# A change to a kernel

A Trainium2 kernel in raw Bass. Each change is traced through the code before it is run; then its result is given, and at the end why.

## The inputs

From the reference program:

~~~python
D_MODEL = 1024
BATCH = 1
SEQ = 512
DEPTH = 2
CHUNK = 64
N_MIXERS = 2
RWKV_HEAD = 64
RWKV_HEADS = D_MODEL // RWKV_HEAD
DECAY_LORA = 64
AAA_LORA = 64
MV_LORA = 32
GATE_LORA = 160
GN_EPS = 64e-5
CONV_WIDTH = 31
FFN_CONV_WIDTH = 3
D_FF = 2816
MEM_TOKENS = 256
XATTN_HEADS = 4
XATTN_HEAD_DIM = D_MODEL // XATTN_HEADS
NORM_EPS = 1e-6
LN_EPS = 1e-5
DEPTH_2 = 1
Q_BLOCK = 128
GLA_HEADS = 4
GLA_DK = 64
GLA_DV = 128
GLA_LOWRANK = 16
GLA_TAU = 16.0
FOX_HEADS = 8
FOX_HD = 64
CONV_W = 3
EPS = 1e-6
GLA_WIDTH = GLA_HEADS * GLA_DV
FOX_WIDTH = FOX_HEADS * FOX_HD
IN_SPLITS = (GLA_HEADS * GLA_DK, GLA_HEADS * GLA_DK, GLA_WIDTH, GLA_WIDTH, GLA_LOWRANK,
             FOX_WIDTH, FOX_WIDTH, FOX_WIDTH, FOX_HEADS, D_MODEL, D_MODEL)
IN_COLS = sum(IN_SPLITS)
IN_OFFSETS = tuple(int(v) for v in np.cumsum(IN_SPLITS)[:-1])
_drawn_inputs = setup_inputs
def setup_inputs(seed=0):
    out = dict(first_inputs(seed))
    for name, value in second_inputs(seed + 1).items():
        if name != "x":
            out[name + "_2"] = value
    return out
def setup_inputs(seed=0):
    import zlib
    import numpy as np
    out = dict(_drawn_inputs(seed))
    spreads = {}
    factors = {'mem_norm_g': 4.211,
     'norm_xattn_g': 6.365,
     'rwkv_w1': 2.908,
     'rwkv_w2': 2.832,
     'rwkv_ln_b': 3.326,
     'conv_b_in': 4.234,
     'conv_ln_b': 4.352,
     'conv_b_out': 2.736,
     'norm_mix_g_2': 3.566,
     'gla_alpha_b_2': 3.462,
     'gla_out_norm_g_2': 8.0,
     'fox_q_norm_g_2': 8.0,
     'fox_k_norm_g_2': 8.0,
     'gate_b_2': 3.801,
     'norm_ffn_g_2': 12.033,
     'conv_b_2': 16.646,
     'norm_final_g_2': 7.821}
    for name, (base, spread) in spreads.items():
        noise = np.random.default_rng([zlib.crc32(name.encode()), seed]).standard_normal(out[name].shape)
        drawn = base * np.exp(spread * noise) if base else spread * noise
        out[name] = __import__('jax').numpy.asarray(drawn.astype(out[name].dtype))
    for name, factor in factors.items():
        out[name] = (out[name] * factor).astype(out[name].dtype)
    return out
~~~

## The kernel

This version passes the check below. Parts that the changes do not touch are left out, as marked.

~~~python
from contextlib import ExitStack
import numpy as np
import concourse.bass as bass
from concourse import mybir
F32 = mybir.dt.float32
F32R = mybir.dt.float32r
ALU = mybir.AluOpType
ACT = mybir.ActivationFunctionType
AX = mybir.AxisListType
P = 128
D = 1024
KT = D // P
T = 512
# ... lines 14 to 16 left out
BLOCKS = 8
SLOTS = 4
CH = 64
NCH = T // CH
# ... lines 21 to 57 left out
def constants():
# ... lines 59 to 62 left out
    common = np.concatenate([f(s == t), np.ones((P, P), np.float32), f(same64)], 1)
# ... lines 64 to 69 left out
    scan = np.broadcast_to(f(np.arange(T) % CH != 0)[None, :], (P, T))
# ... lines 71 to 83 left out
    return {
        "c_common": common,
# ... lines 86 to 106 left out
class Plan:
    def __init__(self):
        self.total, self.first = {}, {}
    def take(self, stage, **counts):
        for what, n in counts.items():
            self.first[stage, what] = self.total.get(what, 0)
            self.total[what] = self.first[stage, what] + n
# ... lines 114 to 116 left out
    def __call__(self, stage, what):
        return self.first[stage, what]
def build_program(nc, dram):
# ... lines 120 to 173 left out
    with ctx:
        cursor = [2048]
        def size(shape):
            return 4 * int(np.prod(shape[1:]))
        def at(name, shape, dtype, offset):
            assert offset + size(shape) <= nc.sbuf_usable_end, (name, offset)
            return nc.alloc_sbuf_tensor_at(name, shape, dtype, offset=offset)
        def place(name, shape, dtype=F32):
            t = at(name, shape, dtype, cursor[0])
            cursor[0] += (size(shape) + 31) // 32 * 32
# ... lines 184 to 195 left out
        common = place("common", [P, 3 * P])
# ... lines 197 to 205 left out
        ident, ones, blk64 = (common[:, j * P:(j + 1) * P] for j in range(3))
# ... lines 207 to 214 left out
        seq = {n: place("seq_" + n, [P, 16, 4, CH]) for n in "wakr"}
        v_at = cursor[0]
        seq["v"] = place("seq_v", [P, 16, 4, CH])
# ... lines 218 to 233 left out
        def core(name, shape):
            r = next(r for r in room if r[0] + size(shape) <= r[1])
            r[0] += size(shape)
            return at("core_" + name, shape, F32, r[0] - size(shape))
        def both(name, shape):
            return [core(name + str(j), shape) for j in range(2)]
        TMA = core("tma", [P, 4, 384])
        TZ = core("tz", [P, 4, 256])
        TBK = both("tbk", [P, 4, 256])
        AR = both("ar", [P, 4, 192])
        BE = both("be", [P, 4, 192])
        c_core = core("consts", [P, CONST_COLS["c_core"]])
        BB, KB, VB = (core(n, [P, 4, P]) for n in ("bb", "kb", "vb"))
        XX, UU, SS = (core(n, [P, 4, P]) for n in ("x", "u", "s"))
        VT, AD, ND, T1, AO32, AO64 = (both(n, [P, 4, P]) for n in ("vt", "ad", "nd", "t1", "ao32", "ao64"))
        CC = both("c", [P, 4, CH])
# ... lines 250 to 318 left out
        psum = ctx.enter_context(nc.psum_tensor("psum", [P, 8, T], F32))
        bank = [psum[:, i, :] for i in range(8)]
# ... lines 321 to 373 left out
        PPE = numbered("AC", "N", "BE", "T")
        PV, PA = {"load": 1, "AC": 2, "N": 4, "BE": 6}, {"load": 1, "V": 2, "T": 4}
# ... lines 376 to 384 left out
        def _(sp):
            for j in range(4):
                sp.dma_start(xt[:, 2 * j:2 * j + 2, 1:T + 1], dram["x"][:, 2 * j:2 * j + 2, :]).then_inc(x_in[j], 16)
                if j == 1:
                    sp.dma_start(par[:, :], dram["par"]).then_inc(par_in, 16)
            sp.dma_start(common[:, :], dram["c_common"]).then_inc(common_in, 16)
            sp.dma_start(selk[:, :, :], dram["c_prep"].rearrange("p (k h) -> p k h", k=4)).then_inc(selk_in, 16)
            with sp.Fori(0, UNITS // SLOTS) as i:
                for s in range(SLOTS):
                    sp.wait_ge(split_done, i * SLOTS + s + 1)
                    sp.dma_start(raw[:, s, :], dram["weights"][i * SLOTS + s]).then_inc(raw_in[s], 16)
        @block.gpsimd
        def _(pool):
            pool.sem_inc(split_done, UC)
            with pool.Fori(0, UNITS // SLOTS) as i:
                for s in range(SLOTS):
                    pool.wait_ge(split_hi, i * SLOTS + s + 1)
                    pool.tensor_tensor(wl[:, s, :], raw[:, s, :], wh[:, s, :].bitcast(F32),
                                       ALU.subtract).then_inc(split_done, 1)
        @block.tensor
        def _(pe):
            pe.sem_inc(units_used, UC)
            pe.sem_inc(sq_used, SC)
            pe.sem_inc(core_pe, NCPE)
            pe.sem_inc(bonus_mm, SC)
            def product(out, slot, b, hi, lo, start, stop):
                w_h, w_l = wh[:, slot, b * P:(b + 1) * P], wl[:, slot, b * P:(b + 1) * P]
                pe.matmul(out, w_h, hi, start=start, stop=False)
                pe.matmul(out, w_h, lo, start=False, stop=False)
                return pe.matmul(out, w_l, hi, start=False, stop=stop)
            def split_unit(u):
                pe.wait_ge(split_done, u + 1 + UC)
            def free_bank(t):
                pe.wait_ge(evacuated, t + 1)
            def part(stage, k):
                pe.wait_ge(lo_ready, plan(stage, "split") + k + 1 + SC)
            def dense(stage, source, hi, lo, n=T, units=None, skip=0, also=None):
                u0, t0 = UNIT0[stage] + skip, plan(stage, "tile") + skip
                with pe.Fori(0, (units or dict(STREAM)[stage]) // SLOTS) as i:
                    for s in range(SLOTS):
                        split_unit(i * SLOTS + (u0 + s))
                        free_bank(i * SLOTS + (t0 + s))
                        for k in range(KT):
                            if s == 0:
                                part(source, k)
                            mm = product(bank[(t0 + s) % 4][:, 0:n], (u0 + s) % SLOTS, k,
                                         hi[:, k, 0:n], lo[:, k, 0:n], k == 0, k == KT - 1)
                        mm.then_inc(units_used, 1)
                        if also:
                            also(i, s)
            def tile(stage, j, source, hi, lo):
                u, t = UNIT0[stage] + j, plan(stage, "tile") + j
                split_unit(u)
                free_bank(t)
                for k in range(KT):
                    part(source, k)
                    ins = product(bank[t % 4][:, :], u % SLOTS, k, hi[:, k, :], lo[:, k, :], k == 0, k == KT - 1)
                ins.then_inc(units_used, 1)
            def norm_total(stage):
                pe.wait_ge(sq_used, plan(stage, "sq") + KT + SC)
                pe.matmul(bank[4][:, :], ones, rstd[:, :], start=True, stop=True).then_inc(sum_mm, 1)
            def down(stage, source, hi, lo):
                u0, t0 = UNIT0[stage], plan(stage, "tile")
                with pe.Fori(0, 2) as i:
                    for s in range(4):
                        free_bank(i * 4 + (t0 + s))
                        for k in range(FT):
                            j = 3 * s + k // BLOCKS
                            if k % BLOCKS == 0:
                                split_unit(i * 12 + (u0 + j))
                            if s == 0:
                                part(source, k)
                            mm = product(bank[(t0 + s) % 4][:, :], (u0 + j) % SLOTS, k % BLOCKS,
                                         hi[:, k, :], lo[:, k, :], k == 0, k == FT - 1)
                            if k % BLOCKS == BLOCKS - 1 or k == FT - 1:
                                mm.then_inc(units_used, 1)
            def norm_sum(stage, n=T):
                for k in range(KT):
                    pe.wait_ge(sq_ready, plan(stage, "sq") + k + 1)
                    pe.matmul(bank[4][:, 0:n], ones, sq[:, k % 2, 0:n], start=(k == 0),
                              stop=(k == KT - 1)).then_inc(sq_used, 1)
            pe.wait_ge(common_in, 16)
            norm_total("norm0")
            split_unit(0)
            for j, m in enumerate("wa"):
                free_bank(j)
                for k in range(KT):
                    part("mix" + m, k)
                    mm = product(bank[j][:, :], 0, k, mixh[j][:, k, :], mixl[j][:, k, :], k == 0, k == KT - 1)
                mm.then_inc(units_used if j else tile_full, 1)
            for j in range(2):
                split_unit(1 + j)
                free_bank(2 + j)
                for k in range(KT):
                    part("mixg", k)
                    mm = product(bank[2 + j][:, :], 1 + j, k, mixh[0][:, k, :], mixl[0][:, k, :],
                                 k == 0, k == KT - 1)
                mm.then_inc(units_used, 1)
            part("mid", 0)
            for stage in ("w2", "a2"):
                u, t0 = UNIT0[stage], plan(stage, "tile")
                split_unit(u)
                for j in range(KT):
                    free_bank(t0 + j)
                    product(bank[(t0 + j) % 4][:, :], u % SLOTS, j, midh[:, :], midl[:, :], True, True)\
                        .then_inc(units_used if j == KT - 1 else tile_full, 1)
            dense("k", "mixk", mixh[1], mixl[1])
            dense("r", "mixr", mixh[0], mixl[0], units=4)
            pe.wait_ge(selk_in, 16)
            def knorm_sum(i, s):
                for j in (2 * s, 2 * s + 1):
                    pe.wait_ge(sq_ready, plan("knorm", "sq") + j + 1)
                    pe.matmul(psum[0:8, 4 + j // 4, :], selk[:, j % 4, :], sq[:, j % 2, :], start=(j % 4 == 0),
                              stop=(j % 4 == 3)).then_inc(sq_used, 1)
            dense("r", "mixr", mixh[0], mixl[0], units=4, skip=4, also=knorm_sum)
            for j in range(KT):
                tile("v", j, "mixv", mixh[1], mixl[1])
                if j % 2 == 0:
                    pe.wait_ge(rn_ready, 1)
                    pe.wait_ge(bsel_in, 16)
                    for n in (j, j + 1):
                        if n >= 2:
                            pe.wait_ge(kk_ready, n - 1)
                        pe.matmul(bank[4 + n % 2][:, :], bsel[0:8, n % 4, :], bonus[0:8, n // 4, :], start=True,
                                  stop=True).then_inc(bsel_mm, 1)
                else:
                    for n in (j - 1, j):
                        pe.wait_ge(scan_ready, n + 1)
                        pe.matmul(psum[0:8, 6 + n // 4, :], selk[:, n % 4, :], sq[:, n % 2, :], start=(n % 4 == 0),
# ... lines 514 to 519 stand in the diff
                    pe.wait_ge(core_v, count(r, NCV, NCV + CV[what] + g))
                def seen_a(what, g):
                    pe.wait_ge(core_a, count(r, NCA, NCA + CA[what] + g))
                def each(step, count_=True):
                    for g in range(2):
                        for j, q in enumerate((2 * g, 2 * g + 1)):
# ... lines 526 to 533 stand in the diff
                    return mm(b[:, j * 256 + P:j * 256 + 256], ND[c][:, q, :], AD[c][:, q, :])
                def s3(o, g, j, q):
                    if j == 0:
                        seen_a("M2", g)
                    b = bank[o + n]
                    mm(b[:, j * 256:j * 256 + P], TMA[:, q, 256:384], T1[c][:, q, :])
                    mm(b[:, j * 256 + P:j * 256 + 256], TMA[:, q, 256:384], TMA[:, q, P:256])
                    return mm(bank[o + 2][:, j * P:(j + 1) * P], TMA[:, q, P:256], TMA[:, q, 256:384])
                def s4(o, g, j, q):
                    if j == 0:
                        seen_v("T2", g)
                        seen_a("M4", g)
                    b = bank[o + c]
                    mm(b[:, j * 256:j * 256 + P], TMA[:, q, 256:384], TMA[:, q, 0:P])
                    return mm(b[:, j * 256 + P:j * 256 + 256], TMA[:, q, P:256], TMA[:, q, 256:384])
                def s5(o, g, j, q):
                    if j == 0:
                        seen_v("T3", g)
                        seen_a("M8", g)
                    return mm(bank[o + n][:, j * P:(j + 1) * P], TMA[:, q, 256:384], TMA[:, q, 0:P])
# ... lines 554 to 560 stand in the diff
                        seen_a("TT", g)
                    b = bank[o + c]
                    mm(b[:, j * 256:j * 256 + P], TZ[:, q, 0:P], TZ[:, q, P:256])
                    return mm(b[:, j * 256 + P:j * 256 + 256], TZ[:, q, P:256], TZ[:, q, 0:P])
                def s8(o, g, j, q):
                    if j == 0:
                        seen_v("TZ", g)
                    return mm(bank[o + n][:, j * P:(j + 1) * P], AO64[c][:, q, :], TMA[:, q, 0:P])
                def sx(o, g, j, q):
                    x_ = bank[o + 2][:, j * P:(j + 1) * P]
                    mm(x_, AR[c][:, q, 0:P], SS[:, q, :], stop=False)
                    return mm(x_, BE[c][:, q, 0:P], VT[c][:, q, :], start=False)
                def s9(o, g, j, q):
                    if j == 0:
                        seen_a("Z", g)
                    return mm(bank[o + c][:, j * P:(j + 1) * P], TZ[:, q, 0:P], TZ[:, q, P:256])
                def su(o, g, j, q):
                    if j == 0:
                        seen_v("T64", g)
                        seen_a("X", g)
                    return mm(bank[o + n][:, j * P:(j + 1) * P], TMA[:, q, 0:P], XX[:, q, :])
                def y_d(o, j):
                    return bank[o + 2][:, j * CH:(j + 1) * CH], bank[o + c][:, j * P:(j + 1) * P]
                def sy(o, g, j, q):
                    y, d = y_d(o, j)
                    mm(y, SS[:, q, :], AR[c][:, q, P:192], start=(j == 0), stop=False)
                    mm(y, VT[c][:, q, :], BE[c][:, q, P:192], start=False, stop=False)
                    return mm(d, TBK[c][:, q, P:256], VT[c][:, q, :], start=(j == 0), stop=False)
                def sz(o, g, j, q):
                    if j == 0:
                        seen_a("U", g)
                    y, d = y_d(o, j)
                    mm(y, UU[:, q, :], CC[c][:, q, :], start=False, stop=(j == 1))
                    return mm(d, TBK[c][:, q, 0:P], UU[:, q, :], start=False, stop=(j == 1))
                pe.wait_ge(pro_v, count(r, NPV, NPV))
                pe.wait_ge(pro_a, count(r, NPA, NPA))
                each(s2)
                pe.wait_ge(core_v, count(r, NCV, NCV))
                pe.wait_ge(core_a, count(r, NCA, NCA))
                def more(what, *groups):
                    if not last:
                        prepare(r, 1, what, groups)
                each(s3)
                each(s4)
                more("AC", 0)
                each(s5)
                more("AC", 1)
                each(s6)
                more("N", 0)
                each(s7)
                more("N", 1)
                each(s8)
                more("BE", 0)
                each(sx)
                more("BE", 1)
                each(s9)
                more("T", 0, 1)
                each(su)
                each(sy, False)
                each(sz)
            def prepare(r, ahead, what, groups=(0, 1)):
                c = (parity(r) + ahead) % 2
                def ready(sem_, per, n):
                    pe.wait_ge(sem_, count(r, per, ahead * per + n))
                for g in groups:
                    b = bank[4 * g + 3]
                    if what == "AC":
                        ready(pro_v, NPV, PV["load"])
                        ready(pro_a, NPA, PA["load"])
                    elif what == "N":
                        ready(pro_v, NPV, PV["AC"] + g)
                    elif what == "BE":
                        ready(pro_a, NPA, PA["V"] + g)
# ... lines 634 to 656 stand in the diff
            for j in range(KT):
                u, t = UNIT0["g2"] + j // 4, plan("g2", "tile") + j
                part("gmid", 1)
                if j % 4 == 0:
                    split_unit(u)
                free_bank(t)
                for b in range(2):
                    mm_ = product(bank[t % 4][:, :], u % SLOTS, 2 * (j % 4) + b, gmidh[:, b, :], gmidl[:, b, :],
                                  b == 0, b == 1)
                mm_.then_inc(units_used if j % 4 == 3 else tile_full, 1)
            pe.wait_ge(cpost_in, 16)
            pe.wait_ge(evacuated, plan("g2", "tile") + 8 + UC)
            for k in range(KT + 2):
                if k < KT:
                    half, q = divmod(k, 4)
                    if k >= 2:
                        pe.wait_ge(post_v, k - 1)
                    pe.matmul(bank[k % 2][:, :], blk64, seq["r"][:, 8 * half:8 * half + 8, q, :], start=True, stop=True)
                    pe.matmul(bank[6 + k % 2][:, :], c_post[0:8, q, :], bonus[0:8, half, :],
                              start=True, stop=True).then_inc(mean_pe, 1)
                if k >= 2:
                    n = k - 2
                    pe.wait_ge(post_sq, n + 1)
                    if n >= 4:
                        pe.wait_ge(post_ln, n - 3)
                    pe.matmul(bank[2 + n % 4][:, :], blk64, sq[:, n % 2, :], start=True, stop=True).then_inc(var_pe, 1)
            pe.wait_ge(post_ln, KT)
            dense("o", "post", acth, actl, units=4)
            norm_sum("norm_mem0", MEM)
            dense("o", "post", acth, actl, units=4, skip=4)
            def values_by_token(l):
                for mt in range(2):
                    for c in range(2):
                        for j in range(4):
                            ins = pe.transpose(bank[4 + 2 * mt + c][:, j * P:(j + 1) * P],
                                               vals[:, 4 * c + j, mt * P:(mt + 1) * P], ident)
                        ins.then_inc(vt_mm, 1)
            def memory_side():
                dense("kv0", "norm_mem0", memh, meml, n=MEM, units=4)
                norm_sum("norm_x0")
                dense("kv0", "norm_mem0", memh, meml, n=MEM, units=12, skip=4)
                pe.wait_ge(rstd_ready, plan("norm_x0", "rstd") + 1)
                pe.wait_ge(evacuated, plan("kv0", "tile") + 16 + UC)
                values_by_token(0)
            def attention(l):
                def scores(h):
                    for tt in range(4):
                        for k in range(2):
                            ins = pe.matmul(bank[4 + tt // 2][:, (tt % 2) * MEM:(tt % 2 + 1) * MEM],
                                            query[:, 2 * h + k, tt * P:(tt + 1) * P], keys[:, 2 * h + k, :],
                                            start=(k == 0), stop=(k == 1))
                    ins.then_inc(sc_mm, 1)
                dense(f"q{l}", f"norm_x{l}", acth, actl, units=4)
                pe.wait_ge(vt_ready, 4 * (l + 1))
                pe.wait_ge(evacuated, plan(f"q{l}", "tile") + 2 + UC)
                scores(0)
                dense(f"q{l}", f"norm_x{l}", acth, actl, units=4, skip=4)
                pe.wait_ge(evacuated, plan(f"q{l}", "tile") + 8 + UC)
                pe.wait_ge(p_exp, 4 * l + 1)
                scores(1)
                for h in range(4):
                    n = 4 * l + h
                    pe.wait_ge(p_ready, n + 1)
                    if h:
                        pe.wait_ge(pt_v, n)
                        pe.wait_ge(pt_a, n)
                    for mt in range(2):
                        for tt in range(4):
                            ins = pe.transpose(bank[6 + mt][:, tt * P:(tt + 1) * P],
                                               prob[:, h % 2, tt, mt * P:(mt + 1) * P], ident)
                    ins.then_inc(pt_mm, 1)
                    if h < 2:
                        pe.wait_ge(p_exp, n + 2)
                        scores(h + 2)
                    pe.wait_ge(pt_v, n + 1)
                    pe.wait_ge(pt_a, n + 1)
                    for dt in range(2):
                        t = plan(f"heads{l}", "tile") + 2 * h + dt
                        free_bank(t)
                        for mt in range(2):
# ... lines 737 to 748 left out
            def convolution():
# ... lines 750 to 773 left out
                for k in range(KT):
                    pe.wait_ge(u_ready, k + 1)
                    ins = pe.matmul(bank[5][:, :], ones, ub[:, k, :], start=(k == 0), stop=(k == KT - 1))
# ... lines 777 to 784 left out
            def hybrid():
# ... lines 786 to 788 left out
                pe.matmul(bank[4][:, :], ones, acc_x[:, :], start=True, stop=True)
                pe.matmul(bank[5][:, :], ones, acc_y[:, :], start=True, stop=True).then_inc(sum_mm, 1)
# ... lines 791 to 795 left out
                for j in range(8):
# ... lines 797 to 799 left out
                    for k in range(4):
                        ins = pe.transpose(bank[4 + tt][:, k * P:(k + 1) * P],
                                           (gv if j < 4 else fv)[:, k, tt * P:(tt + 1) * P], ident)
# ... lines 803 to 812 left out
                def chunk_kv(c):
                    if c >= 4:
                        pe.wait_ge(kv_ready, c - 3)
                    r = slice(64 * (c % 2), 64 * (c % 2) + 64)
# ... lines 817 to 825 left out
                def gla_scores(h):
                    r, p = slice(64 * (h % 2), 64 * (h % 2) + 64), h // 2
                    if h >= 2:
                        pe.wait_ge(gla_scale, h - 1)
                    for tt in range(4):
                        t_ = slice(tt * P, (tt + 1) * P)
                        ins = pe.matmul(bank[4 + h % 2][:, t_], gqk[r, 2 + p, t_], gqk[r, p, t_], start=True, stop=True)
                    ins.then_inc(gs_mm, 1)
                def gla_head(h):
                    r, p = slice(64 * (h % 2), 64 * (h % 2) + 64), h // 2
# ... lines 836 to 842 left out
                    for c in range(1, NCH):
                        ins = pe.matmul(o[:, c * CH:(c + 1) * CH], states[r, c - 1, p, :],
                                        gqk[r, p, c * CH:(c + 1) * CH], start=False, stop=(c == NCH - 1))
                    ins.then_inc(go_mm, 1)
                def gla_sum(h):
                    pe.wait_ge(sq_ready, plan("gla", "sq") + h + 1)
                    pe.matmul(bank[4 + h % 2][:, :], ones, sq[:, h % 2, :], start=True, stop=True).then_inc(sq_used, 1)
# ... lines 850 to 853 left out
                for b in range(2):
                    for tt in range(2):
                        for p in range(2):
                            ins = pe.transpose(bank[6 + b][:, tt * 256 + p * P:tt * 256 + (p + 1) * P],
                                               gqk[:, 2 + p, (2 * b + tt) * P:(2 * b + tt + 1) * P], ident)
# ... lines 859 to 883 left out
                def fox_scores(h):
                    r, p = slice(64 * (h % 2), 64 * (h % 2) + 64), h // 2
                    for qt in range(4):
# ... lines 887 to 891 left out
                        ins = pe.matmul(bank[b][:, o + qt * P:o + n], ident, fmask, start=False, stop=True)
# ... lines 893 to 901 left out
                for h in range(8):
# ... lines 903 to 907 left out
                    for kt in range(4):
                        for qt in range(kt, 4):
                            b, o = ((0, 0), (1, 0), (2, 0), (2, 256))[kt]
                            ins = pe.transpose(bank[b][:, o + (qt - kt) * P:o + (qt - kt + 1) * P],
                                               fp[:, h % 2, FOX_OFF[qt] + kt * P:FOX_OFF[qt] + (kt + 1) * P], ident)
# ... lines 913 to 927 left out
                with pe.Fori(0, 2) as i:
# ... lines 929 to 951 left out
        def _(act):
# ... lines 953 to 970 left out
            def square(stage, source, n=T, ready=None):
                with act.Fori(0, KT // 2) as i:
# ... lines 973 to 988 left out
            def high_part(stage, to, n=T, count=KT, before=None, then=None):
# ... lines 990 to 992 left out
                with act.Fori(0, count // 2) as i:
# ... lines 994 to 1002 left out
            def tile_seq(name, rounds=2):
                u0, t0 = UNIT0[name], plan(name, "tile")
                with act.Fori(0, rounds) as i:
                    for s in range(4):
                        act.wait_ge(units_used, i * 4 + (u0 + s + 1 + UC))
                        hold()
                        act.activation(seq[name][:, bass.ds(i * 8, 8), s, :],
                                       bank_of(t0 + s)[:, :].rearrange("p (c t) -> p c t", t=CH),
                                       ACT.Identity).then_inc(evacuated, 1)
                        weight_high(u0 + s + SLOTS, i)
            def deltas(stage, buf, per, bias=None, skip=0, count=8):
                t0, x0 = plan(stage, "tile"), plan(stage, "x") + skip
                with act.Fori(0, count // 4) as i:
# ... lines 1016 to 1022 left out
            def deltas_normed(stage, buf, per, norm, gain=None, split=True, bias=None):
# ... lines 1024 to 1050 left out
                else:
                    with act.Fori(0, 2) as i:
# ... lines 1053 to 1066 left out
            with act.Fori(0, KT) as k:
# ... lines 1068 to 1091 left out
            for n in range(4):
# ... lines 1093 to 1096 left out
                for j in range(4 * (n % 2), 4 * (n % 2) + 4):
# ... lines 1098 to 1102 left out
                    act.activation(seq[to][:, 8 * half:8 * half + 8, q, :],
                                   bank_of(plan(stage, "tile") + j)[:, :].rearrange("p (c t) -> p c t", t=CH),
# ... lines 1105 to 1115 left out
            for s in range(4):
                for j in (2 * s, 2 * s + 1):
                    act.wait_ge(sq_used, plan("knorm", "sq") + j + 1)
                    act.activation(sq[:, j % 2, :].rearrange("p (c t) -> p c t", t=CH),
# ... lines 1120 to 1122 left out
                act.activation(seq["r"][:, 8:16, s, :], bank[s].rearrange("p (c t) -> p c t", t=CH),
# ... lines 1124 to 1129 left out
            for p in range(4):
                for j in (2 * p, 2 * p + 1):
                    act.wait_ge(units_used, UNIT0["v"] + j + 1 + UC)
                    act.activation(seq["v"][:, 8 * (j // 4):8 * (j // 4) + 8, j % 4, :],
                                   bank[j % 4].rearrange("p (c t) -> p c t", t=CH), ACT.Identity).then_inc(evacuated, 1)
# ... lines 1135 to 1148 left out
            def core_load(r, ahead):
# ... lines 1150 to 1154 left out
                for h in range(2):
                    p = slice(64 * h, 64 * h + 64)
                    act.activation(BB[p, :, p], seq["a"][p, it, :, :], ACT.Identity)
                    act.activation(VB[p, :, p], seq["v"][p, it, :, :], ACT.Identity)
                act.activation(AR[c][:, :, P:192], seq["r"][:, it, :, :], ACT.Identity).then_inc(pro_a, 1)
            def core_prepared(r, ahead, what, groups=(0, 1)):
                c = (parity(r) + ahead) % 2
                for g in groups:
                    b = bank[4 * g + 3]
                    if what == "V":
# ... lines 1165 to 1170 left out
            def core_round(r, last=False):
                c, n = parity(r), 1 - parity(r)
                def pe_step(what, g):
                    act.wait_ge(core_pe, count(r, NCPE, NCPE + CPE[what] + g))
                for g in range(2):
                    pe_step("M2", g)
                    act.activation(TMA[:, 2 * g:2 * g + 2, P:384], two(bank[4 * g + c]), ACT.Identity).then_inc(core_a, 1)
                for g in range(2):
                    pe_step("M4", g)
                    act.activation(TMA[:, 2 * g:2 * g + 2, P:256], two(bank[4 * g + n])[:, :, P:256], ACT.Identity)
                    act.activation(TMA[:, 2 * g:2 * g + 2, 256:384], two(bank[4 * g + 2][:, 0:256]),
                                   ACT.Identity).then_inc(core_a, 1)
                if not last:
                    core_load(r, 1)
                for g in range(2):
                    pe_step("M8", g)
                    act.activation(TMA[:, 2 * g:2 * g + 2, 256:384], two(bank[4 * g + c])[:, :, P:256],
                                   ACT.Identity).then_inc(core_a, 1)
                for g in range(2):
                    pe_step("TT", g)
                    act.activation(TZ[:, 2 * g:2 * g + 2, :], two(bank[4 * g + 2]), ACT.Identity).then_inc(core_a, 1)
                if not last:
                    core_prepared(r, 1, "V", [0])
                for what, to, b in (("Z", TZ[:, :, P:256], n), ("X", XX, 2)):
                    for g in range(2):
                        pe_step(what, g)
                        act.activation(to[:, 2 * g:2 * g + 2, :], two(bank[4 * g + b][:, 0:256]),
                                       ACT.Identity).then_inc(core_a, 1)
                    if what == "Z" and not last:
                        core_prepared(r, 1, "V", [1])
                if not last:
                    core_prepared(r, 1, "T")
                for g in range(2):
                    pe_step("U", g)
                    act.activation(UU[:, 2 * g:2 * g + 2, :], two(bank[4 * g + n][:, 0:256]),
                                   ACT.Identity).then_inc(core_a, 1)
                for g in range(2):
                    pe_step("Y", g)
                    hold()
                    act.activation(seq["r"][:, index(r), 2 * g:2 * g + 2, :], two(bank[4 * g + 2][:, 0:P]),
                                   ACT.Identity).then_inc(core_a, 1)
# ... lines 1212 to 1215 left out
            with act.Fori(0, 7) as i:
                core_round((i, 0))
                core_round((i, 1))
            core_round(14)
            core_round(15, last=True)
# ... lines 1221 to 1236 left out
            def post_ln_(k):
                act.wait_ge(var_pe, k + 1)
                act.activation(grs[:, k, :], bank[2 + k % 4][:, :], ACT.Ln, bias=b_gn, scale=1.0 / CH).then_inc(post_ln, 1)
            for k in range(KT):
# ... lines 1241 to 1244 left out
                act.activation(sq[:, k % 2, :].rearrange("p (c t) -> p c t", t=CH),
# ... lines 1246 to 1265 left out
            def evac(stage, to, func=ACT.Identity, n=T, count=None, skip=0, bias=None):
                u0, t0 = UNIT0[stage] + skip, plan(stage, "tile") + skip
                with act.Fori(0, (count or dict(STREAM)[stage]) // 4) as i:
# ... lines 1269 to 1319 left out
            def ffn(l):
# ... lines 1321 to 1324 left out
                with act.Fori(0, FT // 2) as i:
# ... lines 1326 to 1340 left out
            def convolution():
# ... lines 1342 to 1345 left out
                def gated(first, rounds):
                    u0, t0 = UNIT0["cin"] + 4 * first, plan("cin", "tile")
                    with act.Fori(0, rounds) as i:
# ... lines 1349 to 1364 left out
                def diagonals(k0, first=0):
                    for s in range(2):
                        for j in range(PETAPS):
                            ins = act.activation(diag[s][:, j, :], ident, ACT.Identity,
# ... lines 1369 to 1391 left out
                with act.Fori(0, KT // 2) as i:
# ... lines 1393 to 1409 left out
            def hybrid():
# ... lines 1411 to 1442 left out
                act.activation(le[:, :, :], le[:, :, :], ACT.Ln, bias=ones[:, 0:1]).then_inc(log_ready, 1)
# ... lines 1444 to 1521 left out
                for h in range(8):
# ... lines 1523 to 1527 left out
                    r, p = slice(64 * (h % 2), 64 * (h % 2) + 64), h // 2
# ... lines 1529 to 1536 left out
                with act.Fori(0, 2) as i:
# ... lines 1538 to 1559 left out
        def _(dve):
# ... lines 1561 to 1574 left out
            def normed(stage, source, gain, h=None, l=None, n=T):
                dve.wait_ge(rstd_ready, plan(stage, "rstd") + 1)
                with dve.Fori(0, KT // 2) as i:
# ... lines 1578 to 1583 left out
            def residual(stage, buf, skip=0, count=KT):
                t0 = plan(stage, "tile") + skip
                with dve.Fori(0, count // 2) as i:
# ... lines 1587 to 1590 left out
            def residual_normed(stage, buf, norm, gain, acc, col=0):
# ... lines 1592 to 1596 left out
                with dve.Fori(0, KT // 2) as i:
# ... lines 1598 to 1629 left out
            with dve.Fori(0, KT) as k:
# ... lines 1631 to 1635 left out
            def mix(m, name):
# ... lines 1637 to 1641 left out
                if name in "wagk":
                    with dve.Fori(0, KT // 2) as i:
# ... lines 1644 to 1652 left out
                with dve.Fori(0, KT // 2) as i:
# ... lines 1654 to 1684 left out
            def chunks(ap):
                return ap.rearrange("p (c t) -> p c t", t=CH)
            def cumulate(k):
                half, q = divmod(k, 4)
                c_, W_ = cs[:, k % 4, :], seq_tile("w", half, q)
                for c in range(NCH):
                    ins = dve.tensor_tensor_scan(c_[:, c * CH:(c + 1) * CH], ones[:, 0:CH],
# ... lines 1692 to 1717 left out
            def decays(p):
                for k in (2 * p, 2 * p + 1):
# ... lines 1720 to 1728 left out
                    ins = dve.tensor_scalar(plast[:, 8 * half:8 * half + 7, q],
                                            chunks(pp[:, s, :])[:, 0:7, CH - 1], 1.0, None, mul)
# ... lines 1731 to 1747 left out
            for b in (AR[0], AR[1], BB, KB, VB):
# ... lines 1749 to 1757 left out
            def core_load(r, ahead):
# ... lines 1759 to 1762 left out
                for h in range(2):
                    p = slice(64 * h, 64 * h + 64)
                    dve.tensor_scalar(AR[c][p, :, p], seq["w"][p, it, :, :], 1.0, None, mul)
                    ins = dve.tensor_scalar(KB[p, :, p], seq["k"][p, it, :, :], 1.0, None, mul)
                ins.then_inc(pro_v, 1)
            def core_prepared(r, ahead, what, groups=(0, 1)):
                c = (parity(r) + ahead) % 2
                for g in groups:
                    b, q = bank[4 * g + 3], slice(2 * g, 2 * g + 2)
                    dve.wait_ge(pro_pe, count(r, NPPE, ahead * NPPE + PPE[what] + g))
                    if what == "AC":
                        ac = two(b[:, 0:384])
                        chain.step(dve.tensor_tensor(ND[c][:, q, :], ac[:, :, 0:P], mask(m_n16, P), mul))
                        dve.tensor_tensor(CC[c][:, q, :], ac[:, :, P:192], mask(m_ac[:, P:192], CH), mul)
                        chain.wait()
                        dve.tensor_tensor(T1[c][:, q, :], ND[c][:, q, :], mask(ident, P), add).then_inc(pro_v, 1)
                    elif what == "N":
# ... lines 1780 to 1782 left out
                    else:
                        dve.tensor_tensor(BE[c][:, q, :], two(b[:, 0:384]), mask(m_ac, 192), mul).then_inc(pro_v, 1)
            def core_round(r, last=False):
                c, n = parity(r), 1 - parity(r)
                def pe_step(what, g):
                    dve.wait_ge(core_pe, count(r, NCPE, NCPE + CPE[what] + g))
                def act_done(what, g):
                    dve.wait_ge(core_a, count(r, NCA, NCA + CA[what] + g))
                def tt(g):
                    return TMA[:, 2 * g:2 * g + 2, 0:P]
# ... lines 1793 to 1803 left out
                def more(what, *groups):
                    if not last:
                        core_prepared(r, 1, what, groups)
                more("AC", 0)
# ... lines 1808 to 1810 left out
                more("AC", 1)
# ... lines 1812 to 1819 left out
                more("BE", 0)
                more("BE", 1)
# ... lines 1822 to 1833 left out
            for what in ("AC", "N", "BE"):
                core_prepared(0, 0, what)
            with dve.Fori(0, 7) as i:
                chain.enter(i, 8)
                core_round((i, 0))
                core_round((i, 1))
                chain.leave(7, 8)
            core_round(14)
            core_round(15, last=True)
            for k in range(KT):
                y_, v_ = (seq_tile(n, k // 4, k % 4) for n in "rv")
                dve.wait_ge(mean_pe, k + 1)
                dve.scalar_tensor_tensor(out=y_, in0=chunks(bank[k % 2]), scalar=-1.0 / CH, in1=y_, op0=mul, op1=add)
# ... lines 1847 to 1904 left out
            def ffn(l):
# ... lines 1906 to 1920 left out
                with dve.Fori(0, FT // 2) as i:
# ... lines 1922 to 1954 left out
            def convolution():
# ... lines 1956 to 1988 left out
                with dve.Fori(0, 2) as i:
# ... lines 1990 to 1998 left out
                with dve.Fori(0, KT) as k:
# ... lines 2000 to 2003 left out
                with dve.Fori(0, KT) as k:
                    dve.scalar_tensor_tensor(out=ub[:, k, :], in0=ub[:, k, :], scalar=pc("conv_ln_g", k),
                                             in1=rstd[:, :], op0=mul, op1=mul).then_inc(uc_ready, 1)
                with dve.Fori(0, KT // 2) as i:
                    lows("ln", acth, actl, i)
                residual_normed("cout", delta3, "norm_x1", None, [rstd])
            def norm_in_place(stage, gain):
                dve.wait_ge(rstd_ready, plan(stage, "rstd") + 1)
                with dve.Fori(0, KT) as k:
# ... lines 2013 to 2015 left out
            def hybrid():
# ... lines 2017 to 2040 left out
                with dve.Fori(0, KT) as k:
# ... lines 2042 to 2049 left out
                dve.tensor_copy(gdec[:, :, :], eb[:, :, :].rearrange("p a (c t) -> p a c t", t=CH)[:, :, :, CH - 1])\
# ... lines 2051 to 2055 left out
                for c in range(NCH - 1):
# ... lines 2057 to 2060 left out
                    for h in range(2):
                        r, m = slice(64 * h, 64 * h + 64), slice(P * h, P * h + P)
# ... lines 2063 to 2140 left out
                with dve.Fori(0, KT // 2) as i:
# ... lines 2142 to 2152 left out
            def ffn2(scaled):
                t0, v0, g0 = plan("up2", "tile"), plan("up2", "val"), plan("up2", "split")
                with dve.Fori(0, FT // 2) as i:
# ... lines 2156 to 2192 left out
def units_of(w):
    k, n = w.shape
    assert k == BLOCKS * P
    return w.reshape(BLOCKS, P, n // P, P).transpose(2, 1, 0, 3).reshape(n // P, P, BLOCKS * P)
def blocks_of(blocks):
    blocks = list(blocks) + [np.zeros((P, P), np.float32)] * (-len(blocks) % BLOCKS)
    a = np.stack(blocks).reshape(-1, BLOCKS, P, P)
    return a.transpose(0, 2, 1, 3).reshape(-1, P, BLOCKS * P)
def padded(w, rows, cols, r0=0):
    out = np.zeros((rows, cols), np.float32)
    out[r0:r0 + w.shape[0], :w.shape[1]] = w
# ... lines 2204 to 2210 left out
def pack(i):
# ... lines 2212 to 2242 left out
    for n, c in STREAM:
        assert stream[n].shape[0] == c, (n, stream[n].shape)
    vec = lambda a: np.asarray(a, np.float32).reshape(-1, P).T
    taps = lambda a, n: np.asarray(a, np.float32).reshape(a.shape[0], n, P).transpose(2, 1, 0).reshape(P, -1)
# ... lines 2247 to 2264 left out
    assert par.shape == (P, NPAR), par.shape
# ... lines 2266 to 2269 left out
def kernel(**inputs):
# ... lines 2271 to 2274 left out
    dram = {n[3:]: nc.dram_tensor(n, a.shape, F32, kind="ExternalInput").ap() for n, a in arrays.items()}
# ... lines 2276 to 2280 left out
~~~

## The check

Each version is built for the chip and then run in the instruction-level simulator with its race detector on. The run must end, and the outputs must be finite and agree with the reference within bounds. A version can fail by a data race, a semaphore race, a deadlock, NaN or inf, wrong values, a read of memory that it has not written, or a refusal by the build. The simulator fills memory that was never written with NaN and refuses most reads of bytes that still belong to an earlier tile.

## Change 1, to the kernel above

~~~diff
--- before.py
+++ after.py
@@ -514,6 +514,13 @@
                                   stop=(n % 4 == 3)).then_inc(bonus_mm, 1)
             pe.wait_ge(prep_done, 4 + 1)
             pe.wait_ge(evacuated, plan("v", "tile") + 8 + UC)
+            def by_head(out, lhsT, rhs, start=True, stop=True):
+                for h in range(2):
+                    p = slice(CH * h, CH * h + CH)
+                    blocks = rhs.shape[1] == P
+                    ins = pe.matmul(out[p, p] if blocks else out[p, :], lhsT[p, p],
+                                    rhs[p, p] if blocks else rhs[p, :], start=start, stop=stop)
+                return ins
             def core_round(r, last=False):
                 c, n = parity(r), 1 - parity(r)
                 def seen_v(what, g):
@@ -526,8 +533,7 @@
                             ins = step(4 * g, g, j, q)
                         if count_:
                             ins.then_inc(core_pe, 1)
-                def mm(out, lhsT, rhs, start=True, stop=True):
-                    return pe.matmul(out, lhsT, rhs, start=start, stop=stop)
+                mm = by_head
                 def s2(o, g, j, q):
                     b = bank[o + c]
                     mm(b[:, j * 256:j * 256 + P], AD[c][:, q, :], ND[c][:, q, :])
@@ -554,7 +560,7 @@
                 def s6(o, g, j, q):
                     if j == 0:
                         seen_v("T4", g)
-                    pe.transpose(bank[o + 2][:, j * 256:j * 256 + P], TMA[:, q, 0:P], ident)
+                    mm(bank[o + 2][:, j * 256:j * 256 + P], TMA[:, q, 0:P], ident)
                     return mm(bank[o + 2][:, j * 256 + P:j * 256 + 256], AO32[c][:, q, :], TMA[:, q, 0:P])
                 def s7(o, g, j, q):
                     if j == 0:
@@ -634,23 +640,21 @@
                     else:
                         ready(pro_v, NPV, PV["BE"] + g)
                     for j, q in enumerate((2 * g, 2 * g + 1)):
-                        if what == "AC":
-                            ins = pe.matmul(b[:, j * 192:(j + 1) * 192], BB[:, q, :], AR[c][:, q, :], start=True, stop=True)
-                        elif what == "BE":
-                            ins = pe.matmul(b[:, j * 192:(j + 1) * 192], KB[:, q, :], AR[c][:, q, :], start=True, stop=True)
+                        if what in ("AC", "BE"):
+                            keys_ = BB if what == "AC" else KB
+                            by_head(b[:, j * 192:j * 192 + P], keys_[:, q, :], AR[c][:, q, 0:P])
+                            ins = by_head(b[:, j * 192 + P:(j + 1) * 192], keys_[:, q, :], AR[c][:, q, P:192])
                         elif what == "N":
-                            pe.matmul(b[:, j * P:(j + 1) * P], AR[c][:, q, 0:P], BB[:, q, :], start=True, stop=True)
-                            ins = pe.transpose(b[:, 256 + j * P:256 + (j + 1) * P], VB[:, q, :], ident)
+                            by_head(b[:, j * P:(j + 1) * P], AR[c][:, q, 0:P], BB[:, q, :])
+                            ins = by_head(b[:, 256 + j * P:256 + (j + 1) * P], VB[:, q, :], ident)
                         else:
-                            pe.transpose(b[:, j * 256:j * 256 + P], BB[:, q, :], ident)
-                            ins = pe.transpose(b[:, j * 256 + P:j * 256 + 256], KB[:, q, :], ident)
+                            by_head(b[:, j * 256:j * 256 + P], BB[:, q, :], ident)
+                            ins = by_head(b[:, j * 256 + P:j * 256 + 256], KB[:, q, :], ident)
                     ins.then_inc(pro_pe, 1)
             for what in ("AC", "N", "BE", "T"):
                 prepare(0, 0, what)
-            with pe.Fori(0, 7) as i:
-                core_round((i, 0))
-                core_round((i, 1))
-            core_round(14)
+            for r in range(15):
+                core_round(r)
             core_round(15, last=True)
             pe.wait_ge(core_v, NCV * 17)
             pe.wait_ge(core_a, NCA * 17)
~~~

### Trace

1. Hunks in diff order.
 - (a) `by_head` is added. It loops h = 0, 1 with p = 0:64, then 64:128. It issues `pe.matmul(out[p, p] …, lhsT[p, p], rhs[p, p] …)` when `rhs.shape[1] == P`, else out[p, :] with rhs[p, :].
 - (b) `mm = by_head` reaches s2 to s9, sx, su, sy, sz, so banks o+c, o+n, o+2 with o = 0 or 4.
 - (c) The s6 transpose becomes a product with `ident`.
 - (d) `prepare` goes through `by_head`: banks 3 and 7, pro_pe, with AC and BE split at column P of AR.
 - (e) PE's `Fori(0, 7)` becomes `for r in range(15)`.

2. Shapes. `bank[i]` is `psum[:, i, :]`, used as 2-D, so an integer index drops its dim; `AR[c][:, q, 0:P]` is then [128, 128] and `AR[c][:, q, P:192]` is [128, 64]. rhs of ident, ND, AD, T1, TMA, TZ, XX, SS, VT, UU and BB is 128 wide, so the block branch is taken. CC and AR[P:192] are 64 wide, so the out[p, :] branch is taken. Operands start at partition 0 or 64, as does the output. The Trainium skill's tensor page asks that the tile position match the start partitions, at 0/32/64/96, and that holds.

3. Arithmetic on the diagonal. If every true operand is block diagonal by head, then block h of lhsT.T @ rhs is lhsT[p,p].T @ rhs[p,p]. BB and VB are filled at `BB[p, :, p]` and `VB[p, :, p]`, KB and AR[0:128] likewise. For a 64-wide rhs, out[p, :] = lhsT[p,p].T @ rhs[p, :]. The ident product returns the block's transpose. Diagonal values are right on that reading.

4. Does garbage off the diagonal ever enter a later product? Each consumer on PE takes `lhsT[p, p]`, and `rhs[p, p]` or the 64-wide `rhs[p, :]`. `sy` and `sz` write y as out[p, :], all 128 partitions and 64 columns, so `act.activation(seq["r"][...], two(bank[4 * g + 2][:, 0:P]))` reads only written bytes. Off-diagonal contents of TMA, TZ, XX, UU and SS do not reach y through the printed products.

5. Accumulation bits. sy: j = 0 starts y with start=True for h = 0 (partitions 0-63) and h = 1 (64-127), each clearing only its own quadrants of bank o+2. Then VT adds, and j = 1 with start=False finds clear bits and overwrites. For d in bank o+c: j = 0 h = 0 writes rows 0-63, columns 0-63; h = 1 writes rows 64-127, columns 64-127. j = 1 uses columns 128 on, clear bits, overwrite; sz then adds. sx: h = 0 start, h = 1 start, then the two adds, in disjoint quadrants. No clear hits a half-finished sum.

6. Increments. `each` attaches `ins.then_inc(core_pe, 1)` to the h = 1 matmul of j = 1. The tensor page says matmuls complete in program order, so the last one's increment covers the rest. Counts per round are unchanged: one per g per counted step, and pro_pe one per g per `prepare`.

7. Do the two heads collide in a bank? h = 0 sits in row tile 0 and column tile 0, h = 1 in row tile 64 and column tile 64, both into one bank. The PSUM page quotes AWS that different row tiles may not access one bank at the same time, while its measured error is for one bank × quadrant. Here the quadrants are 0-1 against 2-3. A residual risk stays, since the quoted text is broader than the measurement.

8. The unrolled loop. r = 0: `count(0, …)`, c = `parity(0)`; `prepare(0, 1, …)` readies round 1. r = 7 and r = 14 go the same way, with `core_round(15, last=True)` after. The old code already passed ints 14 and 15 and `prepare(0, 0, …)`. ACT and DVE keep their loops, and totals such as `NCV * 17` match. The body of `count` is left out.

9. What do the evacuations read? DVE in `core_prepared`, "AC": `ac = two(b[:, 0:384])`, then `tensor_tensor(ND[c][:, q, :], ac[:, :, 0:P], mask(m_n16, P), mul)`. That reads all 128 partitions × 128 columns per q. PE now writes only rows 0-63 × columns 0-63 and rows 64-127 × columns 64-127 there. Who wrote the other two quarters?

10. Bank 3 (g = 0): earlier `bank[t % 4]` tiles wrote all 512 columns on 128 partitions, so stale finite data.
 Bank 7 (g = 1, `bank[4 * g + 3]`): list PE's writes before the core.
 - norm_total: bank 4.
 - w/a mixing: banks 0, 1. Gate: banks 2, 3. w2/a2, dense k, r, v: `% 4`.
 - knorm_sum: `psum[0:8, 4 + j // 4, :]`, banks 4 and 5.
 - bsel: `bank[4 + n % 2]`, banks 4 and 5.
 - bonus: `psum[0:8, 6 + n // 4, :]`, banks 6 and 7, partitions 0-7 only.
 The whole PE stream up to `prepare(0, 0, "AC")` is printed, so TensorE leaves partitions 8-127 of banks 6 and 7 unwritten. ACT or DVE writes to PSUM in left-out lines cannot be excluded, but no printed line makes one, and before this diff the full-width matmul supplied these bytes.

11. First trip with numbers. `prepare(0, 0, "AC")`, g = 1, j = 0: h = 0 writes bank 7 rows 0-63, columns 0-63; h = 1 writes rows 64-127, columns 64-127. R columns 128-191 are filled for all rows. j = 1 repeats at 192-383. DVE waits on `pro_pe` and reads row 8, column 64 and row 64, column 0: never written, hence NaN. The m_n16 mask cannot help, as NaN times zero is NaN. ND[0][:, 2:4, :] gets NaN off the diagonal, and T1 = ND + ident inherits it.

12. Other places. In "N", bank 7's columns 256-511 get their first, half-filled write. Bank 6 fares likewise: s3 writes `bank[o + 2][:, j * P:…]` diagonally and ACT's M4 line reads `two(bank[4 * g + 2][:, 0:256])` whole. That also picks up unwritten rows, into TMA.

13. Consequence. By step 4 the NaN stays in unused quarters, so the final outputs would remain finite. But the check counts a read of memory the version has not written as a failure in itself, and the read in step 11 is certain on every schedule. It comes before any round runs. The row-tile question of step 7 is only possible. The forecast is a failure at DVE's first g = 1 "AC" evacuation, reading PSUM that no instruction filled. The same event could be reported as NaN on the way; the remaining doubt is whether the dead quarters are noticed.

Verdict before the run: it reads memory that it has not written, or goes out of bounds (chance of passing: 24 in 100).

### Result

The version read memory that it had not written, or went out of bounds.

~~~text
RuntimeError: Attempt to read data for psum tensor psum (id: 1) accessed memory that's partially uninitialized
~~~

## Trying a fix

Steps 9 to 12 found it. The message's "psum (id: 1)" is the one `psum` tensor; "partially uninitialized" fits step 11's read of bank 7 and step 12's of bank 6, though it names no bank. PE must fill both banks once; banks 0 to 5 already have full-width writes.

~~~diff
--- before.py
+++ after.py
@@ -465,4 +465,7 @@
                               stop=(k == KT - 1)).then_inc(sq_used, 1)
             pe.wait_ge(common_in, 16)
+            for b in (6, 7):
+                for j in range(4):
+                    pe.matmul(bank[b][:, j * P:(j + 1) * P], ones, ident, start=True, stop=True)
             norm_total("norm0")
             split_unit(0)
~~~

Eight matmuls fill all 512 columns of banks 6 and 7 on 128 partitions before any other printed use, from constants already waited for, and no semaphore count moves. Later reads of the off-diagonal quarters find finite values, which step 4 keeps out of the outputs. Risks are the left-out evacuations and state update, the unrolled rounds in `count`, and the two row tiles in one bank; they look moderate. Chance of passing: 82 in 100.

The patched version passed the check.

The patched version passed, not run on a chip. The run confirms that filling banks 6 and 7 suffices; it does not show which bank was refused, nor test either bank's fill alone. The patch writes the bytes before they are read and keeps the whole change, at the cost of eight extra constant matmuls on PE. On the printed lines it alters no value that reaches the outputs, so it satisfies the check rather than mending a result that a chip would get wrong. The dead quarters now hold the ones of the fill or data left by earlier writes, not the values that the full-width matmuls put there. No printed line shows another place to mend.

## Why change 1 failed

The deciding rule is the checker's: a DVE or ACT evacuation must not read bytes that nothing has written, whether or not their values matter. Before the change, full-height matmuls wrote each whole block that an evacuation took.

The quarters are dead on PE, whose operands are `lhsT[p, p]` with `rhs[p, p]` or the 64-wide `rhs[p, :]`. On the printed lines a chip would not get wrong results from them; some DVE lines are left out.

The trace in hindsight. The forecast before the run was right. Steps 9 to 11 decided it: the whole-block DVE read, PE's writes to bank 7, and row 8, column 64. The patched version, which fills only banks 6 and 7, supports them.

Step 12 is false in "bank 7's columns 256-511 get their first, half-filled write": "AC" with j = 1 had already written rows 64-127 of columns 256-319 and all rows of 320-383, and the bonus products had written rows 0-7 throughout.

Step 10 admits left-out ACT and DVE lines; the failing run agrees that no write there sufficed. It also settles step 13's doubt whether dead quarters are noticed: the read itself was refused, so the run ended before a NaN could be reported as such. The pass agrees with steps 3 to 5. Step 7's row-tile doubt also stands in the patched version; a simulator pass does not settle it for the chip.

To carry over. When matmuls are narrowed to diagonal blocks while evacuations still read whole blocks, list per PSUM bank which rows and columns were ever written before the first whole read, even if the off-diagonal values are never used.
